# Transformer layer with band attention, gated linear attention, FFN and embedding gate

A Trainium2 kernel in Tile, and a series of changes to it. Each change is traced through the code, then its result is given.

The kernel keeps activations transposed, as 128-row feature tiles by 1056 tokens, and takes the tokens in three chunks of 352 columns. Each weight slab that `weights` loads and each activation that `product` reads is split into an F32R high part and its remainder, and `product` accumulates three matmuls per block into a one-bank `mm` tile. The band attention runs a three-step software pipeline over `work`: `probs` makes a softmax row tile, `transposed` turns it, and `third` multiplies it by the values; the gated linear attention, the feed-forward part and the norms follow. Scalar, vector and Pool instructions evacuate and split, DMAs spill intermediate tiles to DRAM, and Tile derives every semaphore from the tile accesses. Each tag has a fixed number of slots, so once all are taken a tile's first write waits until an earlier tile of its tag has had its last read.

## The inputs

The reference program's inputs, by name, type and shape:

~~~text
x_prompt: float32 [1, 1024, 1024]
x_sample: float32 [1, 32, 1024]
cache_attn_k: float32 [1, 1, 512, 8, 64]
cache_attn_v: float32 [1, 1, 512, 8, 64]
state_gla: float32 [1, 1, 4, 128, 256]
state_conv: float32 [1, 1, 2, 2816]
p_prompt: float32 [1, 1, 1024, 256]
p_sample: float32 [1, 1, 32, 256]
g_pre_mix: float32 [1, 1024]
w_in: float32 [1, 1024, 6672]
w_a2: float32 [1, 16, 512]
b_a2: float32 [1, 512]
g_gla: float32 [1, 1024]
rel_bias: float32 [1, 8, 257]
w_br_a: float32 [1, 1024, 1024]
w_br_b: float32 [1, 512, 1024]
w_out: float32 [1, 1024, 1024]
g_post_mix: float32 [1, 1024]
g_pre_ffn: float32 [1, 1024]
w_up: float32 [1, 1024, 5632]
conv_w: float32 [1, 3, 2816]
conv_b: float32 [1, 2816]
w_down: float32 [1, 2816, 1024]
g_post_ffn: float32 [1, 1024]
g_pre_ple: float32 [1, 1024]
w_ple_gate: float32 [1, 1024, 1024]
w_ple: float32 [1, 256, 1024]
g_post_ple: float32 [1, 1024]
~~~

## The kernel

This version passes the check below.

~~~python
import numpy as np
import concourse.bass as bass
import concourse.bacc as bacc
import concourse.tile as tile
from concourse import mybir
from concourse.bass_utils import run_bass_kernel_spmd
from concourse.masks import make_identity
F32 = mybir.dt.float32
F32R = mybir.dt.float32r
U8 = mybir.dt.uint8
AF = mybir.ActivationFunctionType
ALU = mybir.AluOpType
P = 128
D = 1024
KT = 8
NP = 1024
NS = 32
T = NP + NS
CW = 352
NC = 3
DFF = 2816
FT = 22
EPS = 1e-6
TAU = 16.0
NEG = -3.0e38
G_PRE_MIX, G_GLA, G_POST_MIX, G_PRE_FFN, G_POST_FFN, G_PRE_PLE, G_POST_PLE = range(0, 56, 8)
B_A2, CONV_W, CONV_B = 56, 60, 126
N_VEC = 148
Q0, K0, V0, R0, QB0, KB0, VB0, GA0, GB0 = 0, 4, 8, 16, 24, 28, 32, 36, 44
BAND_GATES = (0, 1, 1, 3)
GLA_GATES = (3, 3, 3, 2)
def emit(tc, a):
    nc = tc.nc
    ve, ac, po, pe, dma = nc.vector, nc.scalar, nc.gpsimd, nc.tensor, nc.sync
    uid = [0]
    def nm(s):
        uid[0] += 1
        return f"{s}_{uid[0]}"
    def pool(name, bufs=1, side="left"):
        return tc.alloc_tile_pool(name=name, bufs=bufs, side=side, reuse_waits="tile")
    def tl(p, shape, dt=F32, tag=None, bufs=None):
        tag = tag or nm("t")
        kw = {} if bufs is None else {"bufs": bufs}
        return p.tile(list(shape), dt, name=nm(tag), tag=tag, **kw)
    psum = tc.alloc_tile_pool(name="psum", bufs=1, space=bass.MemoryType.PSUM)
    dram = tc.alloc_tile_pool(name="dram", bufs=1, space=bass.MemoryType.DRAM)
    def ps_mm():
        return tl(psum, [P, 512], tag="mm", bufs=2)
    def ps_two():
        return tl(psum, [P, 2, 512], tag="two", bufs=2)
    def ps_one():
        return tl(psum, [P, 512], tag="one", bufs=2)
    cst = pool("cst")
    wp = pool("wp")
    ev = pool("ev")
    def evt():
        return tl(ev, [P, T], tag="ev", bufs=4)
    vec = tl(cst, [P, N_VEC], tag="vec")
    dma.dma_start(vec, a["vec"])
    onesM = tl(cst, [P, P], tag="onesM")
    po.memset(onesM, 1.0 / D)
    onesH = tl(cst, [P, P], tag="onesH")
    po.memset(onesH, 1.0 / 256)
    ident = tl(cst, [P, P], tag="ident")
    make_identity(nc, ident)
    rstds = [tl(cst, [P, CW], tag=f"rstd{c}") for c in range(NC)]
    def rstd(s, rows=P):
        c = s.start // CW
        return rstds[c][:rows, s.start - c * CW : s.stop - c * CW]
    convst = tl(cst, [P, FT, 2], tag="convst")
    dma.dma_start(convst, a["state_conv"])
    convo = tl(cst, [P, FT, 4], tag="convo")
    def col(i):
        return vec[:, i : i + 1]
    def weights(src, eng=po):
        raw = tl(wp, [P, KT, P], tag="raw", bufs=2)
        dma.dma_start(raw, src)
        hi = tl(wp, [P, KT, P], F32R, tag="whi", bufs=2)
        lo = tl(wp, [P, KT, P], F32R, tag="wlo", bufs=2)
        ac.activation(hi, raw, AF.Copy)
        eng.tensor_tensor(lo, raw, hi, op=ALU.subtract)
        return hi, lo
    def product(ps, hi, lo, blocks, xh, xl, first=True, last=True):
        n = len(blocks)
        for i, (b, kt) in enumerate(blocks):
            pe.matmul(ps, hi[:, b], xh(kt), start=(first and i == 0), stop=False)
            pe.matmul(ps, hi[:, b], xl(kt), start=False, stop=False)
            pe.matmul(ps, lo[:, b], xh(kt), start=False, stop=(last and i == n - 1))
    def split_hi_lo(hi, lo, src):
        ac.activation(hi, src, AF.Copy)
        ve.tensor_tensor(lo, src, hi, op=ALU.subtract)
    def log_exp():
        tc.keep_in_program_order(ac.preload_act_table_set("natural_log_exp_and_others"))
    def inv_rms(out, acc, ones, tmp):
        n = acc.shape[-1]
        ps = ps_one()[:, :n]
        pe.matmul(ps, ones, acc, start=True, stop=True)
        y0 = tl(tmp, [P, CW], tag="y0", bufs=2)[:, :n]
        t = tl(tmp, [P, CW], tag="y1", bufs=2)[:, :n]
        ac.activation(y0, ps, AF.Ln)
        ac.activation(y0, y0, AF.Exp, scale=-0.5)
        ve.tensor_tensor(t, y0, y0, op=ALU.mult)
        ve.scalar_tensor_tensor(t, t, -0.5, ps, op0=ALU.mult, op1=ALU.mult)
        ve.scalar_tensor_tensor(out, t, 1.5, y0, op0=ALU.add, op1=ALU.mult)
    def sum_squares(acc, i, src, eps_term, tmp, add=ve):
        n = src.shape[-1]
        if i == 0:
            ac.activation(acc, src, AF.Square)
            return
        sq = tl(tmp, [P, CW], tag="sq", bufs=3)[:, :n]
        ac.activation(sq, src, AF.Square)
        if i == 1:
            ve.scalar_tensor_tensor(acc, sq, eps_term, acc, op0=ALU.add, op1=ALU.add)
        else:
            add.tensor_tensor(acc, acc, sq, op=ALU.add)
    d_pl = tl(dram, [8, P, T], tag="d_pl")
    xp = pool("xp", side="right")
    pp = pool("pp", side="right")
    ph = tl(pp, [P, 2, T], F32R, tag="ph")
    pl = tl(pp, [P, 2, T], F32R, tag="pl")
    pin = [tl(pp, [P, T], tag="pin", bufs=2) for kt in range(2)]
    wple = [weights(a["w_ple"][0])]
    for kt in range(2):
        dma.dma_start(pin[kt], a["p"][kt])
        split_hi_lo(ph[:, kt], pl[:, kt], pin[kt])
    st = pool("st", side="right")
    xin = [tl(st, [P, T], tag="xin", bufs=4) for kt in range(KT)]
    for kt in range(4):
        dma.dma_start(xin[kt], a["x"][kt])
    wple.append(weights(a["w_ple"][1]))
    for kt in range(4, KT):
        dma.dma_start(xin[kt], a["x"][kt])
    for n in range(KT):
        hi, lo = wple[n // 4]
        z = tl(pp, [P, T], tag="zple", bufs=2)
        for c in range(NC):
            s = slice(c * CW, (c + 1) * CW)
            ps = ps_mm()[:, :CW]
            product(ps, hi, lo, [(2 * (n % 4) + k, k) for k in range(2)], lambda k: ph[:, k, s], lambda k: pl[:, k, s])
            ac.activation(z[:, s], ps, AF.Copy)
        dma.dma_start(d_pl[n], z)
    xh = tl(xp, [P, KT, T], F32R, tag="xh")
    xl = tl(xp, [P, KT, T], F32R, tag="xl")
    accx = tl(st, [P, T], tag="accx")
    for kt in range(KT):
        x = xin[kt]
        ac.activation(xh[:, kt], x, AF.Copy, scale=col(G_PRE_MIX + kt))
        ve.scalar_tensor_tensor(xl[:, kt], x, col(G_PRE_MIX + kt), xh[:, kt], op0=ALU.mult, op1=ALU.subtract)
        q = accx if kt == 0 else x
        if kt % 2:
            po.tensor_tensor(q, x, x, op=ALU.mult)
        else:
            ac.activation(q, x, AF.Square)
        if kt == 1:
            ve.scalar_tensor_tensor(accx, x, 8 * EPS, accx, op0=ALU.add, op1=ALU.add)
        elif kt > 1:
            ve.tensor_tensor(accx, accx, x, op=ALU.add)
    log_exp()
    for c in range(NC):
        s = slice(c * CW, (c + 1) * CW)
        inv_rms(rstd(s), accx[:, s], onesM, st)
    st.release()
    pp.release()
    def project(n, evac):
        hi, lo = weights(a["w_in"][n])
        for c in range(NC):
            s = slice(c * CW, (c + 1) * CW)
            ps = ps_mm()[:, :CW]
            product(ps, hi, lo, [(k, k) for k in range(KT)], lambda k: xh[:, k, s], lambda k: xl[:, k, s])
            evac(ps, s)
    def to_tile(t):
        return lambda ps, s: ve.tensor_tensor(t[:, s], ps, rstd(s), op=ALU.mult)
    d_ob = tl(dram, [4, P, T], tag="d_ob")
    bp = pool("bp")
    def band_project(hp):
        kf = tl(bp, [P, NP + 512 + NS], tag="kf")
        dma.dma_start(kf[:, NP : NP + 512], a["cache_k"][hp])
        def evac_k(ps, s):
            if s.stop <= NP:
                ve.tensor_tensor(kf[:, s], ps, rstd(s), op=ALU.mult)
            else:
                n = NP - s.start
                ve.tensor_tensor(kf[:, s.start : NP], ps[:, :n], rstd(slice(s.start, NP)), op=ALU.mult)
                ve.tensor_tensor(kf[:, NP + 512 :], ps[:, n:], rstd(slice(NP, T)), op=ALU.mult)
        qf, vf = evt(), evt()
        project(QB0 + hp, lambda ps, s: ve.scalar_tensor_tensor(qf[:, s], ps, 0.125, rstd(s), op0=ALU.mult, op1=ALU.mult))
        project(KB0 + hp, evac_k)
        project(VB0 + hp, to_tile(vf))
        dma.dma_start(a["o_kp"][hp], kf[:, 512:NP])
        dma.dma_start(a["o_ks"][hp], kf[:, NP + 512 :])
        dma.dma_start(a["o_vp"][hp], vf[:, 512:NP])
        dma.dma_start(a["o_vs"][hp], vf[:, NP:])
        vs = tl(bp, [P, 13, 2 * P], F32R, tag="vs")
        def split_v(j, n, src, rows):
            d = vs[:rows, j : j + n]
            ac.activation(d[:, :, 0:64], src[:, :, 0:64], AF.Copy)
            ac.activation(d[:, :, 192:256], src[:, :, 64:128], AF.Copy)
            ve.tensor_tensor(d[:, :, 64:128], src[:, :, 0:64], d[:, :, 0:64], op=ALU.subtract)
            ve.tensor_tensor(d[:, :, 128:192], src[:, :, 64:128], d[:, :, 192:256], op=ALU.subtract)
        for g in range(2):
            ps = ps_one()
            for j in range(4):
                pe.transpose(ps[:, j * P : (j + 1) * P], vf[:, (4 * g + j) * P : (4 * g + j + 1) * P], ident)
            split_v(4 * g, 4, ps.rearrange("p (j f) -> p j f", f=P), P)
        ps = ps_one()
        pe.transpose(ps[:NS, :P], vf[:, NP:], ident)
        split_v(12, 1, ps[:NS, :P].rearrange("p (j f) -> p j f", f=P), NS)
        cv = tl(bp, [P, 4, P], tag="cv")
        dma.dma_start(cv, a["cache_v"][hp])
        split_v(8, 4, cv, P)
        return qf, kf, vs
    def band_head(hp, hd, qf, kf, vs, ob):
        r = slice(64 * hd, 64 * hd + 64)
        o = slice(64 - 64 * hd, 128 - 64 * hd)
        qs = tl(bp, [P, T], F32R, tag="qs", bufs=2)
        ac.activation(qs[r], qf[r], AF.Copy)
        ve.tensor_tensor(qs[o], qf[r], qs[r], op=ALU.subtract)
        kh = tl(bp, [P, NP + 512 + NS], F32R, tag="kh", bufs=2)
        kl = tl(bp, [P, NP + 512 + NS], F32R, tag="kl", bufs=2)
        ac.activation(kh[r], kf[r], AF.Copy)
        ac.activation(kh[o], kf[r], AF.Copy)
        ve.tensor_tensor(kl[r], kf[r], kh[r], op=ALU.subtract)
        ve.tensor_copy(kl[o], kl[r])
        bias = tl(bp, [P, 640], tag="bias", bufs=2)
        dma.dma_start(bias, a["rel"][2 * hp + hd])
        po.memset(bias[64:128, 0:64], NEG)
        po.memset(bias[0:64, 576:640], NEG)
        def probs(q0, nq, k0, w, b0):
            ps = ps_two()
            h = 1 if w <= 512 else 2
            wh = w // h
            sc = ps[:nq, :h, :wh]
            for i in range(h):
                ks = slice(k0 + i * wh, k0 + (i + 1) * wh)
                pe.matmul(ps[:nq, i, :wh], qs[:, q0 : q0 + nq], kh[:, ks], start=True, stop=False)
                pe.matmul(ps[:nq, i, :wh], qs[:, q0 : q0 + nq], kl[:, ks], start=False, stop=True)
            s = tl(bp, [P, 640], tag="s", bufs=2)[:nq, :w]
            sv = s.rearrange("p (h w) -> p h w", h=h)
            bv = bias[:nq, b0 : b0 + w].rearrange("p (h w) -> p h w", h=h)
            sm = tl(bp, [P, 4], tag="sm", bufs=4)
            ve.tensor_tensor_reduce(sv, sc, bv, scale=-1.0, scalar=-NEG, op0=ALU.add, op1=ALU.min, accum_out=sm[:nq, 0:1])
            ac.activation(s, s, AF.Exp, scale=-1.0, bias=sm[:nq, 0:1], accum_out=sm[:nq, 1:2])
            ve.reciprocal(sm[:nq, 2:3], sm[:nq, 1:2])
            ve.tensor_scalar(s, s, sm[:nq, 2:3], None, op0=ALU.mult)
            return s
        def transposed(s, nq, w, ph, pl):
            nb = (w + P - 1) // P
            tp = ps_two()
            tv = tp.rearrange("p a (b q) -> p (a b) q", q=P)
            for b in range(nb):
                n = min(P, w - b * P)
                pe.transpose(tv[:n, b, :nq], s[:, b * P : b * P + n], ident[:nq, :nq])
            full = w // P
            ac.activation(ph[:, :full], tv[:, :full, :nq], AF.Copy)
            ve.tensor_tensor(pl[:, :full], tv[:, :full, :nq], ph[:, :full], op=ALU.subtract)
            if w % P:
                n = w % P
                ac.activation(ph[:n, full], tv[:n, full, :nq], AF.Copy)
                ve.tensor_tensor(pl[:n, full], tv[:n, full, :nq], ph[:n, full], op=ALU.subtract)
        def gather(ps, n, out):
            t = tl(bp, [P, 256], tag="ot", bufs=2)[r, :n]
            ac.activation(t, ps[o, :n], AF.Copy)
            ve.tensor_tensor(out, ps[r, :n], t, op=ALU.add)
        vd = slice(hd * P, hd * P + P)
        def pair(t):
            kb = max(0, 2 * t - 4)
            use = [range(max(0, 2 * t + j - 4), 2 * t + j + 1) for j in range(2)]
            got = {}
            def first(j):
                ka = use[j][0]
                w = len(use[j]) * P
                got[j] = probs((2 * t + j) * P, P, ka * P, w, 640 - w)
            def second(j):
                if j == 0:
                    got["h"] = tl(bp, [P, 6, 2, P], F32R, tag="pt", bufs=3)
                    got["l"] = tl(bp, [P, 6, 2, P], F32R, tag="pt", bufs=3)
                ks = slice(use[j][0] - kb, use[j][-1] + 1 - kb)
                transposed(got[j], P, len(use[j]) * P, got["h"][:, ks, j], got["l"][:, ks, j])
            def third():
                ps = ps_one()
                both = [k for k in use[0] if k in use[1]]
                work = [(k, 0, 2) for k in both]
                work += [(k, j, j + 1) for j in range(2) for k in use[j] if k not in both]
                for i, (k, j0, j1) in enumerate(work):
                    for x in "hl":
                        pe.matmul(ps[:, j0 * P : j1 * P], vs[:, k, vd], got[x][:, k - kb, j0:j1],
                                  start=(i == 0 and x == "h"), stop=(i == len(work) - 1 and x == "l"))
                gather(ps, 256, ob[r, 256 * t : 256 * t + 256])
            return [(lambda: first(0), lambda: second(0), None), (lambda: first(1), lambda: second(1), third)]
        def sample():
            got = {}
            def first():
                got["s"] = probs(NP, NS, NP, 512 + NS, 0)
            def second():
                got["h"] = tl(bp, [P, 6, 2, P], F32R, tag="pt", bufs=3)
                got["l"] = tl(bp, [P, 6, 2, P], F32R, tag="pt", bufs=3)
                transposed(got["s"], NS, 512 + NS, got["h"][:, :, 0, :NS], got["l"][:, :, 0, :NS])
            def third():
                ps = ps_one()
                for k in range(5):
                    n = P if k < 4 else NS
                    for x in "hl":
                        pe.matmul(ps[:, :NS], vs[:n, 8 + k, vd], got[x][:n, k, 0, :NS],
                                  start=(k == 0 and x == "h"), stop=(k == 4 and x == "l"))
                gather(ps, NS, ob[r, NP:])
            return [(first, second, third)]
        return [w for t in range(4) for w in pair(t)] + sample()
    d_ga = tl(dram, [8, P, T], tag="d_ga")
    d_gb = tl(dram, [8, P, T], tag="d_gb")
    todo_gates = [(n, w, d) for n in range(8) for w, d in ((GA0, d_ga), (GB0, d_gb))]
    def gates(cnt):
        for n, w0, dst in todo_gates[:cnt]:
            g = evt()
            project(w0 + n, to_tile(g))
            ac.activation(g, g, AF.Sigmoid)
            dma.dma_start(dst[n], g)
        del todo_gates[:cnt]
    for hp in range(4):
        qf, kf, vs = band_project(hp)
        ob = evt()
        work = band_head(hp, 0, qf, kf, vs, ob) + band_head(hp, 1, qf, kf, vs, ob)
        for i in range(len(work) + 2):
            if i < len(work):
                work[i][0]()
            if 1 <= i <= len(work):
                work[i - 1][1]()
            if i >= 2 and work[i - 2][2]:
                work[i - 2][2]()
        dma.dma_start(d_ob[hp], ob)
        gates(BAND_GATES[hp])
    bp.release()
    d_oa = tl(dram, [8, P, T], tag="d_oa")
    d_sr = tl(dram, [8, P, T], tag="d_sr")
    gp = pool("gp")
    alr = tl(gp, [16, T], tag="alr")
    wa2 = tl(gp, [16, 512], tag="wa2")
    dma.dma_start(wa2, a["w_a2"])
    war = tl(gp, [P, KT, 16], tag="war")
    dma.dma_start(war, a["w_alr"])
    was = tl(gp, [P, KT, 48], F32R, tag="was")
    zero = tl(gp, [P, KT, 16], tag="zero")
    po.memset(zero, 0.0)
    ve.tensor_copy(was[:, :, 16:32], zero)
    ve.tensor_copy(was[:, :, 0:16], war)
    ve.tensor_tensor(was[:, :, 32:48], war, was[:, :, 0:16], op=ALU.subtract)
    for c in range(NC):
        s = slice(c * CW, (c + 1) * CW)
        ps = ps_mm()[:48, :CW]
        for kt in range(KT):
            pe.matmul(ps, was[:, kt], xh[:, kt, s], start=(kt == 0), stop=False)
            pe.matmul(ps, was[:, kt], xl[:, kt, s], start=False, stop=(kt == KT - 1))
        ac.activation(alr[:, s], ps[32:48], AF.Copy)
        ve.tensor_tensor(alr[:, s], ps[0:16], alr[:, s], op=ALU.add)
        ve.tensor_tensor(alr[:, s], alr[:, s], rstd(s, 16), op=ALU.mult)
    masks = tl(gp, [P, 7, 64], U8, tag="masks")
    mf = tl(gp, [P, 64], tag="mf", bufs=2)
    for l in range(7):
        m = 1 << l
        mf = tl(gp, [P, 64], tag="mf", bufs=2)
        po.memset(mf, 1.0)
        v = mf.rearrange("p (n m) -> p n m", m=m)
        pat = [[-2 * m, 64 // m], [0, m]]
        po.affine_select(out=v, in_=v, pattern=pat, compare_op=ALU.is_ge, fill=0.0, base=0, channel_multiplier=1)
        pat = [[2 * m, 64 // m], [0, m]]
        po.affine_select(out=v, in_=v, pattern=pat, compare_op=ALU.is_ge, fill=0.0, base=m - 1, channel_multiplier=-1)
        ve.tensor_copy(masks[:, l], mf)
    eye = tl(gp, [P, P], U8, tag="eye")
    ve.tensor_copy(eye, ident)
    scores = []
    for i in range(2):
        scores.append(tl(gp, [P, P], tag=f"scores{i}"))
        po.memset(scores[i], 0.0)
    scores_s = tl(gp, [NS, NS], tag="scores_s")
    po.memset(scores_s, 0.0)
    SEGS = [(0, 256), (256, 256), (512, 256), (768, 288)]
    def blocks(t, m):
        return t.rearrange("p (n s) -> p n s", s=2 * m)
    def gla_project(h):
        q = tl(gp, [P, T], tag="q")
        k = tl(gp, [P, T], tag="k")
        vt = tl(gp, [P, 9, 256], tag="vt")
        project(Q0 + h, lambda ps, s: ve.scalar_tensor_tensor(q[:, s], ps, float(P ** -0.5), rstd(s), op0=ALU.mult, op1=ALU.mult))
        project(K0 + h, to_tile(k))
        vf = []
        for j in range(2):
            vf.append(evt())
            project(V0 + 2 * h + j, to_tile(vf[j]))
        for n in range(0, 9, 2):
            cnt = min(2, 9 - n)
            ps = ps_one()
            w = P if n < 8 else NS
            for i in range(cnt):
                for j in range(2):
                    pe.transpose(ps[:w, i * 256 + j * P : i * 256 + (j + 1) * P], vf[j][:, (n + i) * P : (n + i) * P + w], ident)
            ac.activation(vt[:w, n : n + cnt], ps[:w, : cnt * 256].rearrange("p (i v) -> p i v", v=256), AF.Copy)
        return q, k, vt
    def gla_rest(h):
        for j in range(2):
            r = evt()
            project(R0 + 2 * h + j, to_tile(r))
            ac.activation(r, r, AF.Silu)
            dma.dma_start(d_sr[2 * h + j], r)
    def gla_head(h, q, k, vt):
        b = tl(gp, [P, T], tag="b")
        ua, ub = tl(gp, [P, T], tag="ua"), tl(gp, [P, T], tag="ub")
        for c in range(NC):
            s = slice(c * CW, (c + 1) * CW)
            ps = ps_one()[:, :CW]
            pe.matmul(ps, wa2[:, h * P : (h + 1) * P], alr[:, s], start=True, stop=True)
            ac.activation(ua[:, s], ps, AF.Abs, bias=col(B_A2 + h))
            ve.tensor_scalar(ub[:, s], ps, col(B_A2 + h), 0.0, op0=ALU.add, op1=ALU.min)
        ac.activation(ua, ua, AF.Exp, scale=-1.0)
        ac.activation(ua, ua, AF.Ln, bias=1.0)
        for n in range(9):
            s = slice(n * P, min(T, n * P + P))
            ve.tensor_tensor_scan(b[:, s], ub[:, s], ua[:, s], 0.0, op0=ALU.add, op1=ALU.subtract)
        bl = tl(gp, [P, 9], tag="bl", bufs=2)
        ac.activation(bl[:, 0:8], b[:, 0:NP].rearrange("p (n s) -> p n s", s=P)[:, :, P - 1], AF.Exp, scale=1.0 / TAU)
        ac.activation(bl[:, 8:9], b[:, T - 1 : T], AF.Exp, scale=1.0 / TAU)
        bo, qo = blocks(b, 1), tl(gp, [P, T // 2], tag="qo")
        ve.tensor_tensor(qo, bo[:, :, 1], bo[:, :, 0], op=ALU.subtract)
        ac.activation(qo, qo, AF.Exp, scale=1.0 / TAU)
        ve.tensor_tensor(qo, qo, blocks(q, 1)[:, :, 1], op=ALU.mult)
        state = None
        for t0, nt in SEGS:
            x = tl(gp, [P, 8, 288], tag="x", bufs=2)
            for l in range(1, 7):
                m = 1 << l
                w = nt if 2 * m <= NS else 256
                d = tl(gp, [P, 288], tag="d", bufs=3)[:, :w]
                bv, dv, xv = blocks(b[:, t0 : t0 + w], m), blocks(d, m), blocks(x[:, l - 1, :w], m)
                ve.tensor_tensor(dv, bv, bv[:, :, m - 1 : m].to_broadcast([P, w // (2 * m), 2 * m]), op=ALU.subtract)
                ac.activation(dv[:, :, 0:m], dv[:, :, 0:m], AF.Exp, scale=-1.0 / TAU)
                ac.activation(dv[:, :, m:], dv[:, :, m:], AF.Exp, scale=1.0 / TAU)
                ve.tensor_tensor(xv[:, :, 0:m], dv[:, :, 0:m], blocks(k[:, t0 : t0 + w], m)[:, :, 0:m], op=ALU.mult)
                ve.tensor_tensor(xv[:, :, m:], dv[:, :, m:], blocks(q[:, t0 : t0 + w], m)[:, :, m:], op=ALU.mult)
            xk, xq = x[:, 6], x[:, 7]
            bv = b[:, t0 : t0 + 256].rearrange("p (n s) -> p n s", s=P)
            ve.tensor_tensor(xk[:, :256].rearrange("p (n s) -> p n s", s=P), bv[:, :, P - 1 : P].to_broadcast([P, 2, P]), bv, op=ALU.subtract)
            if nt > 256:
                ve.tensor_tensor(xk[:, 256:nt], b[:, T - 1 : T].to_broadcast([P, NS]), b[:, NP:T], op=ALU.subtract)
            ac.activation(xk[:, :nt], xk[:, :nt], AF.Exp, scale=1.0 / TAU)
            ve.tensor_tensor(xk[:, :nt], xk[:, :nt], k[:, t0 : t0 + nt], op=ALU.mult)
            ac.activation(xq[:, :nt], b[:, t0 : t0 + nt], AF.Exp, scale=1.0 / TAU)
            ve.tensor_tensor(xq[:, :nt], xq[:, :nt], q[:, t0 : t0 + nt], op=ALU.mult)
            ot = tl(gp, [P, 2, 288], tag="ot", bufs=2)
            for n in range(t0 // P, (t0 + nt + P - 1) // P):
                w = P if n < 8 else NS
                o0 = n * P - t0
                cs = slice(o0, o0 + w)
                top = 7 if n < 8 else 5
                sp = ps_two()
                for l in range(1, top):
                    m = 1 << l
                    pe.matmul(sp[:w, 0, 64 * (l - 1) : 64 * (l - 1) + w // 2], x[:, l - 1, cs], blocks(x[:, l - 1, cs], m)[:, :, m:], start=True, stop=True)
                pe.matmul(sp[:w, 1, 0:w], k[:, n * P : n * P + w], q[:, n * P : n * P + w], start=True, stop=True)
                pe.matmul(sp[:w, 1, P : P + w // 2], k[:, n * P : n * P + w], qo[:, n * 64 : n * 64 + w // 2], start=True, stop=True)
                sc = scores[n % 2] if n < 8 else scores_s
                ve.copy_predicated(sc, eye[:w, :w], sp[:w, 1, 0:w])
                for l in range(top):
                    m = 1 << l
                    src = sp[:w, 0, 64 * (l - 1) : 64 * (l - 1) + w // 2] if l else sp[:w, 1, P : P + w // 2]
                    ve.copy_predicated(blocks(sc, m)[:, :, m:], masks[:w, l, : w // 2].rearrange("p (n m) -> p n m", m=m), src.rearrange("p (n m) -> p n m", m=m))
                if n == 8:
                    state = tl(gp, [P, 256], tag="state", bufs=3)
                    dma.dma_start(state, a["state_gla"][h])
                ps = ps_one()
                for j in range(2):
                    f = slice(j * P, (j + 1) * P)
                    pe.matmul(ps[:, j * P : j * P + w], vt[:w, n, f], sc, start=True, stop=(n == 0))
                    if n:
                        pe.matmul(ps[:, j * P : j * P + w], state[:, f], xq[:, cs], start=False, stop=True)
                ac.activation(ot[:, :, cs], ps[:, :256].rearrange("p (j t) -> p j t", t=P)[:, :, :w], AF.Copy)
                kp = ps_one()
                pe.transpose(kp[:w, :P], xk[:, cs], ident)
                kt = tl(gp, [P, P], tag="kt", bufs=2)
                ac.activation(kt[:w], kp[:w, :P], AF.Copy)
                up = ps_one()[:, :256]
                pe.matmul(up, kt[:w], vt[:w, n], start=True, stop=True)
                new = tl(gp, [P, 256], tag="state", bufs=3)
                if n == 0:
                    ve.tensor_copy(new, up)
                else:
                    ve.scalar_tensor_tensor(new, state, bl[:, n : n + 1], up, op0=ALU.mult, op1=ALU.add)
                state = new
                if n == 7:
                    dma.dma_start(a["o_gp"][h], state)
                if n == 8:
                    dma.dma_start(a["o_gs"][h], state)
            sr = tl(gp, [P, 2, 288], tag="sr", bufs=2)
            dma.dma_start(sr[:, :, :nt], d_sr[2 * h : 2 * h + 2, :, t0 : t0 + nt].rearrange("j p t -> p j t"))
            sq = tl(gp, [P, 2, 288], tag="sq2")
            ac.activation(sq[:, :, :nt], ot[:, :, :nt], AF.Square)
            acc = tl(gp, [P, 288], tag="acc2")[:, :nt]
            ve.scalar_tensor_tensor(acc, sq[:, 0, :nt], 2 * EPS, sq[:, 1, :nt], op0=ALU.add, op1=ALU.add)
            rs = tl(gp, [P, 288], tag="rs2")[:, :nt]
            inv_rms(rs, acc, onesH, gp)
            for j in range(2):
                o = ot[:, j, :nt]
                ve.scalar_tensor_tensor(o, o, col(G_GLA + 2 * h + j), rs, op0=ALU.mult, op1=ALU.mult)
                ve.tensor_tensor(o, o, sr[:, j, :nt], op=ALU.mult)
            dma.dma_start(d_oa[2 * h : 2 * h + 2, :, t0 : t0 + nt].rearrange("j p t -> p j t"), ot[:, :, :nt])
    for h in range(4):
        q, k, vt = gla_project(h)
        gla_rest(h)
        gla_head(h, q, k, vt)
        gates(GLA_GATES[h])
    xp.release()
    bo = pool("bo", side="right")
    bh = tl(bo, [P, 4, T], F32R, tag="bh")
    bl = tl(bo, [P, 4, T], F32R, tag="bl")
    for kt in range(4):
        t = evt()
        dma.dma_start(t, d_ob[kt])
        split_hi_lo(bh[:, kt], bl[:, kt], t)
    d_tb = tl(dram, [8, P, T], tag="d_tb")
    for n2 in range(4):
        hi, lo = weights(a["w_br_b"][n2])
        for i in range(2):
            n = 2 * n2 + i
            g = evt()
            dma.dma_start(g, d_gb[n])
            for c in range(NC):
                s = slice(c * CW, (c + 1) * CW)
                ps = ps_mm()[:, :CW]
                product(ps, hi, lo, [(4 * i + k, k) for k in range(4)], lambda k: bh[:, k, s], lambda k: bl[:, k, s])
                ve.tensor_tensor(g[:, s], ps, g[:, s], op=ALU.mult)
            dma.dma_start(d_tb[n], g)
    bo.release()
    gp.release()
    op = pool("op")
    oh = tl(op, [P, KT, T], F32R, tag="oh")
    ol = tl(op, [P, KT, T], F32R, tag="ol")
    for kt in range(KT):
        t = evt()
        dma.dma_start(t, d_oa[kt])
        split_hi_lo(oh[:, kt], ol[:, kt], t)
    mp = pool("mp", side="right")
    mh = tl(mp, [P, KT, T], F32R, tag="mh")
    ml = tl(mp, [P, KT, T], F32R, tag="ml")
    for n in range(KT):
        hi, lo = weights(a["w_br_a"][n])
        g, t = evt(), evt()
        dma.dma_start(g, d_ga[n])
        dma.dma_start(t, d_tb[n])
        for c in range(NC):
            s = slice(c * CW, (c + 1) * CW)
            ps = ps_mm()[:, :CW]
            product(ps, hi, lo, [(k, k) for k in range(KT)], lambda k: oh[:, k, s], lambda k: ol[:, k, s])
            ve.tensor_tensor(g[:, s], ps, g[:, s], op=ALU.mult)
            ve.tensor_tensor(g[:, s], g[:, s], t[:, s], op=ALU.add)
            split_hi_lo(mh[:, n, s], ml[:, n, s], g[:, s])
    op.release()
    ev.release()
    def chunk(c):
        return slice(c * CW, (c + 1) * CW)
    def post_norm(c, z, acc, g, resid, keep, g_next, nh, nl, tmp):
        s = chunk(c)
        log_exp()
        rs = tl(tmp, [P, CW], tag="rs", bufs=2)
        inv_rms(rs, acc, onesM, tmp)
        acc2 = tl(tmp, [P, CW], tag="accn", bufs=2)
        for kt in range(KT):
            r = tl(tmp, [P, CW], tag="res", bufs=3)
            dma.dma_start(r, resid[kt, :, s])
            zz = z[:, kt]
            ve.scalar_tensor_tensor(zz, zz, col(g + kt), rs, op0=ALU.mult, op1=ALU.mult)
            ve.tensor_tensor(zz, zz, r, op=ALU.add)
            dma.dma_start(keep[kt, :, s], zz)
            if g_next is None:
                continue
            ac.activation(nh[:, kt, s], zz, AF.Copy, scale=col(g_next + kt))
            ve.scalar_tensor_tensor(nl[:, kt, s], zz, col(g_next + kt), nh[:, kt, s], op0=ALU.mult, op1=ALU.subtract)
            sum_squares(acc2, kt, zz, 8 * EPS, tmp, po)
        if g_next is not None:
            inv_rms(rstd(s), acc2, onesM, tmp)
    d_x1 = tl(dram, [8, P, T], tag="d_x1")
    d_x2 = tl(dram, [8, P, T], tag="d_x2")
    hp_ = pool("hp")
    hh = tl(hp_, [P, KT, T], F32R, tag="hh")
    hl = tl(hp_, [P, KT, T], F32R, tag="hl")
    zp = pool("zp")
    for cs in ((0,), (1,), (2,)):
        zs = {c: tl(zp, [P, KT, CW], tag="z", bufs=2) for c in cs}
        accs = {c: tl(zp, [P, CW], tag="accz", bufs=2) for c in cs}
        for n in range(KT):
            hi, lo = weights(a["w_out"][n], (po, ve)[n % 2])
            for c in cs:
                s = chunk(c)
                ps = ps_mm()[:, :CW]
                product(ps, hi, lo, [(k, k) for k in range(KT)], lambda k: mh[:, k, s], lambda k: ml[:, k, s])
                ac.activation(zs[c][:, n], ps, AF.Copy)
                sum_squares(accs[c], n, zs[c][:, n], 8 * EPS, zp)
        for c in cs:
            post_norm(c, zs[c], accs[c], G_POST_MIX, a["x"], d_x1, G_PRE_FFN, hh, hl, zp)
    zp.release()
    mp.release()
    yp = pool("yp")
    y = tl(yp, [P, KT, T], tag="y")
    up = pool("up", side="right")
    fp = pool("fp", side="right")
    GW = 2 + NP + 2 + NS
    def up_tile(f):
        gx = tl(fp, [P, GW], tag="gx", bufs=2)
        av = tl(fp, [P, T], tag="av", bufs=2)
        po.memset(gx[:, 0:2], 0.0)
        po.tensor_copy(gx[:, NP + 2 : NP + 4], convst[:, f])
        def evac_g(ps, s):
            if s.stop <= NP:
                ve.tensor_tensor(gx[:, s.start + 2 : s.stop + 2], ps, rstd(s), op=ALU.mult)
            else:
                n = NP - s.start
                ve.tensor_tensor(gx[:, s.start + 2 : NP + 2], ps[:, :n], rstd(slice(s.start, NP)), op=ALU.mult)
                ve.tensor_tensor(gx[:, NP + 4 :], ps[:, n:], rstd(slice(NP, T)), op=ALU.mult)
        w = [weights(a["w_up"][FT + f]), weights(a["w_up"][f])]
        order = [(0, 0), (0, 1), (0, 2), (1, 0), (1, 1), (1, 2)]
        if f == 0:
            order = [(0, 0), (0, 1), (1, 0), (1, 1), (0, 2), (1, 2)]
        for j, c in order:
            s = chunk(c)
            ps = ps_mm()[:, :CW]
            product(ps, w[j][0], w[j][1], [(k, k) for k in range(KT)], lambda k: hh[:, k, s], lambda k: hl[:, k, s])
            if j == 0:
                evac_g(ps, s)
            else:
                ve.tensor_tensor(av[:, s], ps, rstd(s), op=ALU.mult)
        gc = tl(fp, [P, GW - 2], tag="gc", bufs=1)
        L = GW - 2
        cw = [col(CONV_W + 3 * f + i) for i in range(3)]
        ac.activation(gc, gx[:, 0:L], AF.Identity, scale=cw[0], bias=col(CONV_B + f))
        ve.scalar_tensor_tensor(gc, gx[:, 1 : L + 1], cw[1], gc, op0=ALU.mult, op1=ALU.add)
        ve.scalar_tensor_tensor(gc, gx[:, 2 : L + 2], cw[2], gc, op0=ALU.mult, op1=ALU.add)
        po.tensor_copy(convo[:, f, 0:2], gx[:, NP : NP + 2])
        po.tensor_copy(convo[:, f, 2:4], gx[:, GW - 2 : GW])
        ac.activation(gc, gc, AF.Gelu_apprx_tanh)
        ve.tensor_tensor(av[:, 0:NP], gc[:, 0:NP], av[:, 0:NP], op=ALU.mult)
        ve.tensor_tensor(av[:, NP:T], gc[:, NP + 2 :], av[:, NP:T], op=ALU.mult)
        uh = tl(up, [P, T], F32R, tag="uh", bufs=5)
        ul = tl(up, [P, T], F32R, tag="ul", bufs=5)
        split_hi_lo(uh, ul, av)
        return uh, ul
    groups = [range(0, 2)] + [range(i, i + 4) for i in range(2, FT, 4)]
    todo = [f for g in groups for f in g]
    u = {}
    def down(gi, cs, post):
        g = groups[gi]
        nk = len(g)
        per = 2
        for n2 in range(KT // per):
            hi, lo = weights(a["w_down"][gi * 4 + n2])
            for i in range(per):
                n = per * n2 + i
                for c in cs:
                    s = chunk(c)
                    ps = ps_mm()[:, :CW]
                    product(ps, hi, lo, [(4 * i + 4 - nk + k, k) for k in range(nk)], lambda k: u[g[k]][0][:, s], lambda k: u[g[k]][1][:, s])
                    if gi == 0:
                        ac.activation(y[:, n, s], ps, AF.Copy)
                    else:
                        ve.tensor_tensor(y[:, n, s], y[:, n, s], ps, op=ALU.add)
                    if post is not None:
                        sum_squares(post[c], n, y[:, n, s], 8 * EPS, np_)
    u[0] = up_tile(0)
    for gi, g in enumerate(groups):
        for f in g[1:]:
            u[f] = up_tile(f)
        if gi + 1 < len(groups):
            u[groups[gi + 1][0]] = up_tile(groups[gi + 1][0])
            down(gi, (0, 1, 2), None)
    dma.dma_start(a["o_conv"], convo)
    fp.release()
    eh, el = hh, hl
    np_ = pool("np")
    accs = {c: tl(np_, [P, CW], tag=f"accy{c}") for c in range(NC)}
    for cs in ((0,), (1,), (2,)):
        down(len(groups) - 1, cs, accs)
        for c in cs:
            post_norm(c, y[:, :, chunk(c)], accs[c], G_POST_FFN, d_x1, d_x2, G_PRE_PLE, eh, el, np_)
    up.release()
    pp = pool("pp", side="right")
    for cs in ((0,), (1,), (2,)):
        accs = {c: tl(pp, [P, CW], tag="accp", bufs=2) for c in cs}
        for n in range(KT):
            hi, lo = weights(a["w_ple_gate"][n], (po, ve)[n % 2])
            for c in cs:
                s = chunk(c)
                ps = ps_mm()[:, :CW]
                product(ps, hi, lo, [(k, k) for k in range(KT)], lambda k: eh[:, k, s], lambda k: el[:, k, s])
                g = tl(pp, [P, CW], tag="gate", bufs=3)
                t = tl(pp, [P, CW], tag="plt", bufs=3)
                dma.dma_start(t, d_pl[n, :, s])
                ve.tensor_tensor(g, ps, rstd(s), op=ALU.mult)
                ac.activation(g, g, AF.Sigmoid)
                ve.tensor_tensor(y[:, n, s], t, g, op=ALU.mult)
                sum_squares(accs[c], n, y[:, n, s], 8 * EPS, pp)
        for c in cs:
            post_norm(c, y[:, :, chunk(c)], accs[c], G_POST_PLE, d_x2, a["y"], None, None, None, pp)
    pp.release()
    np_.release()
    yp.release()
    hp_.release()
    wp.release()
    cst.release()
    dram.release()
    psum.release()
def _slabs(w, cols):
    k = w.shape[0]
    out = np.stack([w[:, c : c + P].reshape(k // P, P, P).transpose(1, 0, 2) for c in cols])
    return np.ascontiguousarray(out)
def _packed(s, per):
    n, p, k, c = s.shape
    return np.ascontiguousarray(s.reshape(n // per, per, p, k, c).transpose(0, 2, 1, 3, 4).reshape(n // per, p, per * k, c))
def _tiles(v):
    return v.reshape(-1, P).T
def kernel(**inputs):
    i = {k: np.asarray(v) for k, v in inputs.items()}
    f = np.float32
    arr = {}
    x = np.concatenate([i["x_prompt"][0], i["x_sample"][0]], axis=0)
    arr["x"] = np.ascontiguousarray(x.T).reshape(KT, P, T)
    p = np.concatenate([i["p_prompt"][0, 0], i["p_sample"][0, 0]], axis=0)
    arr["p"] = np.ascontiguousarray(p.T).reshape(2, P, T)
    w_in = i["w_in"][0]
    cols = list(range(0, 3072, P)) + list(range(3088, 3088 + 3 * 512, P)) + list(range(4624, 6672, P))
    arr["w_in"] = _slabs(w_in, cols)
    arr["w_alr"] = np.ascontiguousarray(w_in[:, 3072:3088].reshape(KT, P, 16).transpose(1, 0, 2))
    arr["w_a2"] = np.ascontiguousarray(i["w_a2"][0])
    tiles8 = list(range(0, D, P))
    arr["w_br_a"] = _slabs(i["w_br_a"][0], tiles8)
    arr["w_br_b"] = _packed(_slabs(i["w_br_b"][0], tiles8), 2)
    arr["w_out"] = _slabs(i["w_out"][0], tiles8)
    arr["w_ple_gate"] = _slabs(i["w_ple_gate"][0], tiles8)
    arr["w_ple"] = _packed(_slabs(i["w_ple"][0], tiles8), 4)
    arr["w_up"] = _slabs(i["w_up"][0], list(range(0, 2 * DFF, P)))
    wd = np.concatenate([np.zeros((2 * P, D), f), i["w_down"][0]], axis=0)
    arr["w_down"] = np.concatenate([_packed(_slabs(wd[g * 512 : (g + 1) * 512], tiles8), 2) for g in range(6)], axis=0)
    conv_w = i["conv_w"][0].reshape(3, FT, P).transpose(2, 1, 0).reshape(P, 3 * FT)
    arr["vec"] = np.ascontiguousarray(np.concatenate(
        [_tiles(i[n][0]) for n in ("g_pre_mix", "g_gla", "g_post_mix", "g_pre_ffn", "g_post_ffn", "g_pre_ple", "g_post_ple")]
        + [_tiles(i["b_a2"][0]), conv_w, _tiles(i["conv_b"][0])], axis=1))
    arr["state_gla"] = np.ascontiguousarray(i["state_gla"][0, 0])
    arr["state_conv"] = np.ascontiguousarray(i["state_conv"][0, 0].reshape(2, FT, P).transpose(2, 1, 0))
    arr["cache_k"] = np.ascontiguousarray(i["cache_attn_k"][0, 0].reshape(512, 4, P).transpose(1, 2, 0))
    arr["cache_v"] = np.ascontiguousarray(i["cache_attn_v"][0, 0].reshape(4, P, 4, P).transpose(2, 1, 0, 3))
    at = np.clip(512 + np.arange(P)[:, None] - np.arange(640)[None, :], -128, 128) + 128
    arr["rel"] = np.ascontiguousarray(i["rel_bias"][0][:, at])
    outs = {
        "y": (KT, P, T), "o_kp": (4, P, 512), "o_vp": (4, P, 512), "o_ks": (4, P, NS), "o_vs": (4, P, NS),
        "o_gp": (4, P, 256), "o_gs": (4, P, 256), "o_conv": (P, FT, 4),
    }
    nc = bacc.Bacc("TRN2", target_bir_lowering=False, num_devices=1)
    a, feed = {}, {}
    for n, v in arr.items():
        feed[f"in_{n}"] = v
        a[n] = nc.dram_tensor(f"in_{n}", v.shape, mybir.dt.from_np(v.dtype), kind="ExternalInput").ap()
    for n, s in outs.items():
        a[n] = nc.dram_tensor(f"out_{n}", s, F32, kind="ExternalOutput").ap()
    with tile.TileContext(nc, schedule_with_timeline_sim=True) as tc:
        emit(tc, a)
    r = run_bass_kernel_spmd(nc, [feed], core_ids=[0]).results[0]
    o = {n: np.asarray(r[f"out_{n}"]) for n in outs}
    y = o["y"].reshape(D, T).T
    def rows(v):
        n = v.shape[-1]
        return np.ascontiguousarray(v.reshape(8, 64, n).transpose(2, 0, 1))[None, None]
    conv = o["o_conv"].transpose(2, 1, 0).reshape(4, DFF)
    return (
        np.ascontiguousarray(y[:NP])[None], np.ascontiguousarray(y[NP:])[None],
        rows(o["o_kp"]), rows(o["o_vp"]),
        o["o_gp"][None, None], np.ascontiguousarray(conv[0:2])[None, None],
        rows(o["o_ks"]), rows(o["o_vs"]),
        o["o_gs"][None, None], np.ascontiguousarray(conv[2:4])[None, None],
    )
~~~

## The check

Each version is built for the chip and then run in the instruction-level simulator with its race detector on. The run must end, and the outputs must be finite and agree with the reference within bounds. A version can fail by a data race (a PSUM bank conflict among them), a semaphore race, a deadlock, NaN or inf, wrong values, a read of memory that it has not written, or a refusal by the build. The simulator fills memory that was never written with NaN and refuses most reads of bytes that still belong to an earlier tile. Tile gives a tile its slot at its first write; tiles of one tag take their slots in the order in which the code first writes them, while other ready work may be reordered; a deadlock over slots is found when the kernel is built.

## Change 1, to the kernel above

~~~diff
--- before.py
+++ after.py
@@ -77,8 +77,9 @@
         dma.dma_start(raw, src)
         hi = tl(wp, [P, KT, P], F32R, tag="whi", bufs=2)
         lo = tl(wp, [P, KT, P], F32R, tag="wlo", bufs=2)
-        ac.activation(hi, raw, AF.Copy)
-        eng.tensor_tensor(lo, raw, hi, op=ALU.subtract)
+        with tc.high_priority():
+            ac.activation(hi, raw, AF.Copy)
+            eng.tensor_tensor(lo, raw, hi, op=ALU.subtract)
         return hi, lo
     def product(ps, hi, lo, blocks, xh, xl, first=True, last=True):
         n = len(blocks)
@@ -167,7 +168,8 @@
             s = slice(c * CW, (c + 1) * CW)
             ps = ps_mm()[:, :CW]
             product(ps, hi, lo, [(k, k) for k in range(KT)], lambda k: xh[:, k, s], lambda k: xl[:, k, s])
-            evac(ps, s)
+            with tc.high_priority():
+                evac(ps, s)
     def to_tile(t):
         return lambda ps, s: ve.tensor_tensor(t[:, s], ps, rstd(s), op=ALU.mult)
     d_ob = tl(dram, [4, P, T], tag="d_ob")
~~~

The change wraps the hi/lo split in `weights` and the `evac` call in `project` in `tc.high_priority()`. Two things are to be checked: whether the two slots each of `raw`, `whi` and `wlo` can still be freed and taken in code order once the splits are scheduled early, and whether each prioritized `evac` still follows its `product` and gets its destination slot without a circular wait.

`raw` is written by one DMA and read by the two wrapped instructions; `whi` and `wlo` are then read by `product`. At most two splits are live at any line: `wple` keeps two for its loop, `up_tile` makes two and uses both before it returns, and every other caller uses up one at a time. Priority only chooses among ready instructions, and each tag is first written in code order. A third split therefore waits only for reads that stand before it.

Each `evac` reads the `ps` that 24 matmuls write, 8 blocks times 3, and Tile tracks that dependency. While it waits for its destination it holds one of two `mm` slots. `kf` has one slot, freed by the previous `hp`'s output DMAs and `kh` and `kl` splits; `q` and `k` have one each, freed by the previous `gla_head`. Those steps take no `mm` tile, and the `mm` products of `gates` and `gla_rest` come earlier in tag order. The four `ev` slots cover `qf`, `vf`, `ob` and a gate tile. Each of these waits points backwards in the code, so they form no circle; `pt`'s wait for a later `third` is as before, and that `third` needs a `one` tile and no `mm` tile.

Verdict: it passes the check.

Result: the version passed the check.

## Change 2, on top of change 1

~~~diff
--- before.py
+++ after.py
@@ -245,20 +245,13 @@
             ve.reciprocal(sm[:nq, 2:3], sm[:nq, 1:2])
             ve.tensor_scalar(s, s, sm[:nq, 2:3], None, op0=ALU.mult)
             return s
-        def transposed(s, nq, w, ph, pl):
-            nb = (w + P - 1) // P
-            tp = ps_two()
-            tv = tp.rearrange("p a (b q) -> p (a b) q", q=P)
-            for b in range(nb):
-                n = min(P, w - b * P)
-                pe.transpose(tv[:n, b, :nq], s[:, b * P : b * P + n], ident[:nq, :nq])
-            full = w // P
-            ac.activation(ph[:, :full], tv[:, :full, :nq], AF.Copy)
-            ve.tensor_tensor(pl[:, :full], tv[:, :full, :nq], ph[:, :full], op=ALU.subtract)
-            if w % P:
-                n = w % P
-                ac.activation(ph[:n, full], tv[:n, full, :nq], AF.Copy)
-                ve.tensor_tensor(pl[:n, full], tv[:n, full, :nq], ph[:n, full], op=ALU.subtract)
+        def transposed(parts, nq, out):
+            tp = ps_one()
+            for i, (s, k0, n) in enumerate(parts):
+                pe.transpose(tp[:n, i * nq : (i + 1) * nq], s[:, k0 : k0 + n], ident[:nq, :nq])
+            tv = tp[: parts[0][2], : len(parts) * nq].rearrange("p (b q) -> p b q", q=nq)
+            ac.activation(out[0], tv, AF.Copy)
+            ve.tensor_tensor(out[1], tv, out[0], op=ALU.subtract)
         def gather(ps, n, out):
             t = tl(bp, [P, 256], tag="ot", bufs=2)[r, :n]
             ac.activation(t, ps[o, :n], AF.Copy)
@@ -274,10 +267,14 @@
                 got[j] = probs((2 * t + j) * P, P, ka * P, w, 640 - w)
             def second(j):
                 if j == 0:
-                    got["h"] = tl(bp, [P, 6, 2, P], F32R, tag="pt", bufs=3)
-                    got["l"] = tl(bp, [P, 6, 2, P], F32R, tag="pt", bufs=3)
-                ks = slice(use[j][0] - kb, use[j][-1] + 1 - kb)
-                transposed(got[j], P, len(use[j]) * P, got["h"][:, ks, j], got["l"][:, ks, j])
+                    got["h"] = tl(bp, [P, 6, 2, P], F32R, tag="pt", bufs=4)
+                    got["l"] = tl(bp, [P, 6, 2, P], F32R, tag="pt", bufs=4)
+                n = min(4, len(use[j]))
+                k0 = use[j][0] - kb
+                transposed([(got[j], b * P, P) for b in range(n)], P, [got[x][:, k0 : k0 + n, j] for x in "hl"])
+                if j == 1 and len(use[1]) == 5:
+                    both = [got[x].rearrange("p k j q -> p (k j) q")[:, 8:12:3] for x in "hl"]
+                    transposed([(got[0], 4 * P, P), (got[1], 4 * P, P)], P, both)
             def third():
                 ps = ps_one()
                 both = [k for k in use[0] if k in use[1]]
@@ -294,9 +291,10 @@
             def first():
                 got["s"] = probs(NP, NS, NP, 512 + NS, 0)
             def second():
-                got["h"] = tl(bp, [P, 6, 2, P], F32R, tag="pt", bufs=3)
-                got["l"] = tl(bp, [P, 6, 2, P], F32R, tag="pt", bufs=3)
-                transposed(got["s"], NS, 512 + NS, got["h"][:, :, 0, :NS], got["l"][:, :, 0, :NS])
+                got["h"] = tl(bp, [P, 6, 2, P], F32R, tag="pt", bufs=4)
+                got["l"] = tl(bp, [P, 6, 2, P], F32R, tag="pt", bufs=4)
+                transposed([(got["s"], b * P, P) for b in range(4)], NS, [got[x][:, :4, 0, :NS] for x in "hl"])
+                transposed([(got["s"], 4 * P, NS)], NS, [got[x][:NS, 4:5, 0, :NS] for x in "hl"])
             def third():
                 ps = ps_one()
                 for k in range(5):
~~~

The change rewrites `transposed` to work in one-bank `ps_one` tiles, defers a pair's fifth score blocks to one joint call, and gives `pt` four slots. Two things are to be checked: whether the `[:, 8:12:3]` view names exactly the blocks that `third` reads for those scores, and whether `got[0]` keeps its `s` slot until the deferred transpose without blocking the next `probs`.

For `t` of 2 and 3 both score ranges hold five blocks. The four-block calls write slots 0 to 3 at `j` 0 and slots 1 to 4 at `j` 1. Flattened as `(k j)`, `[:, 8:12:3]` is indices 8 and 11: slot 4 at `j` 0 and slot 5 at `j` 1, in the order of the two parts. `third` reads slots 1 to 4 at both `j`, slot 0 at `j` 0 and slot 5 at `j` 1, the same ten blocks. Four transposes fill 512 fp32 columns, one bank; the Trainium skill's PSUM page allows this packing because nothing accumulates.

Counted from its head's first item, `got[0]` is item `2t` of `work`, and its joint transpose stands at `i = 2t + 2`, behind `first` of item `2t + 2`. With two `s` slots that item's `ve.tensor_tensor_reduce` waits for the joint call. The joint call needs `got[1]`, which owns the other slot, a `one` tile, and `pt` tiles already written. The waiting `probs` holds a `two` tile, which `transposed` no longer uses. Four `pt` slots hold two pairs' `h` and `l`, so the wait ends.

Verdict: it passes the check.

Result: the version passed the check.

## Change 3, on top of change 2

~~~diff
--- before.py
+++ after.py
@@ -236,7 +236,7 @@
                 ks = slice(k0 + i * wh, k0 + (i + 1) * wh)
                 pe.matmul(ps[:nq, i, :wh], qs[:, q0 : q0 + nq], kh[:, ks], start=True, stop=False)
                 pe.matmul(ps[:nq, i, :wh], qs[:, q0 : q0 + nq], kl[:, ks], start=False, stop=True)
-            s = tl(bp, [P, 640], tag="s", bufs=2)[:nq, :w]
+            s = tl(bp, [P, 640], tag="s", bufs=3)[:nq, :w]
             sv = s.rearrange("p (h w) -> p h w", h=h)
             bv = bias[:nq, b0 : b0 + w].rearrange("p (h w) -> p h w", h=h)
             sm = tl(bp, [P, 4], tag="sm", bufs=4)
~~~

The change raises the slot count of the score tile `s` in `probs` from two to three. Two things are to be checked: whether the `bp` pool with the larger `s` still fits in SBUF beside the other live pools, and whether the slot rotation of `s` keeps `got[0]` intact until the joint transpose in `second` has read it.

`s` is `[P, 640]` in fp32, 2,560 bytes per partition and slot. In the version it starts from, the live pools take 6,912 (`cst`), 24,576 (`wp`), 16,896 (`ev`), 67,584 (`xp`) and 92,160 (`bp`, four `pt` slots of 6,144 included), 208,128 bytes together. The third slot makes it 210,688. The Trainium skill's SBUF page leaves about 208 KiB usable per partition, so the pool fits.

In the first head (the second repeats it nine items later), item `n` of `work` first writes its `s` at `i = n`. The joint transpose of pair `t` reads items `2t` and `2t + 1` at `i = 2t + 2`, just after `first` of item `2t + 2`. That item takes the slot of item `2t - 1`, whose last read is `second` at `i = 2t`. The slot of item `2t` goes to item `2t + 3`, which is first written at `i = 2t + 3`, behind the joint transpose in the code.

Each new `s` thus replaces a tile whose reads all stand earlier, and Tile makes the new first write wait for them. `got[0]` is intact when it is read.

Verdict: it passes the check.

Result: the version passed the check.

## Change 4, on top of change 2

~~~diff
--- before.py
+++ after.py
@@ -236,7 +236,7 @@
                 ks = slice(k0 + i * wh, k0 + (i + 1) * wh)
                 pe.matmul(ps[:nq, i, :wh], qs[:, q0 : q0 + nq], kh[:, ks], start=True, stop=False)
                 pe.matmul(ps[:nq, i, :wh], qs[:, q0 : q0 + nq], kl[:, ks], start=False, stop=True)
-            s = tl(bp, [P, 640], tag="s", bufs=2)[:nq, :w]
+            s = tl(bp, [P, 640], tag="s", bufs=3)[:nq, :w]
             sv = s.rearrange("p (h w) -> p h w", h=h)
             bv = bias[:nq, b0 : b0 + w].rearrange("p (h w) -> p h w", h=h)
             sm = tl(bp, [P, 4], tag="sm", bufs=4)
@@ -267,8 +267,8 @@
                 got[j] = probs((2 * t + j) * P, P, ka * P, w, 640 - w)
             def second(j):
                 if j == 0:
-                    got["h"] = tl(bp, [P, 6, 2, P], F32R, tag="pt", bufs=4)
-                    got["l"] = tl(bp, [P, 6, 2, P], F32R, tag="pt", bufs=4)
+                    got["h"] = tl(bp, [P, 6, 2, P], F32R, tag="pt", bufs=3)
+                    got["l"] = tl(bp, [P, 6, 2, P], F32R, tag="pt", bufs=3)
                 n = min(4, len(use[j]))
                 k0 = use[j][0] - kb
                 transposed([(got[j], b * P, P) for b in range(n)], P, [got[x][:, k0 : k0 + n, j] for x in "hl"])
@@ -291,8 +291,8 @@
             def first():
                 got["s"] = probs(NP, NS, NP, 512 + NS, 0)
             def second():
-                got["h"] = tl(bp, [P, 6, 2, P], F32R, tag="pt", bufs=4)
-                got["l"] = tl(bp, [P, 6, 2, P], F32R, tag="pt", bufs=4)
+                got["h"] = tl(bp, [P, 6, 2, P], F32R, tag="pt", bufs=3)
+                got["l"] = tl(bp, [P, 6, 2, P], F32R, tag="pt", bufs=3)
                 transposed([(got["s"], b * P, P) for b in range(4)], NS, [got[x][:, :4, 0, :NS] for x in "hl"])
                 transposed([(got["s"], 4 * P, NS)], NS, [got[x][:NS, 4:5, 0, :NS] for x in "hl"])
             def third():
~~~

The change raises the slots of `s` from two to three and lowers those of `pt` from four to three. Two things are to be checked: whether `third` can get its `ps_one` slot and free the earlier `pt` tiles while the next pair's `transposed` waits to write `got["l"]`, and whether `got[0]` keeps its `s` slot until the joint transpose has read it.

At each `i`, `second` of item `i - 1` stands before `third` of item `i - 2`, so a new `h` and `l` are wanted while the previous pair's two `pt` tiles await their `third`. With three slots the new `h` gets the last one and the new `l` none. Between pairs, `second(0)` makes one `transposed` call, so one `one` tile is stuck and `third` takes the other.

The sample, item 8, calls `transposed` twice at `i = 9`. The first call's `one` tile waits for its subtraction into `l`, which has no slot. The second call's transpose takes the other `one` tile, and its subtraction writes the same `l`. Pair 3's `third` comes next in tag order, and its `pe.matmul` finds both `one` slots held. Only that `third` frees pair 3's `h` and `l`: `l` waits for `third`, `third` for a `one` tile, both `one` tiles for `l`.

`got[0]` is safe: item `2t + 2` takes the slot of item `2t - 1`. That does not open the circle.

Verdict: it deadlocks.

Result: the version deadlocked.

~~~text
DeadlockException: Deadlock detected!
Tile cv_414_2377 (needed by I-2378, InstDMACopy from kernel.py::211) is waiting for a slot of tag 'cv' of pool 'bp' (bufs=1); all of that tag's slots are held by cv_254_1494.
Tile kf_389_2091 (needed by I-2092, InstDMACopy from kernel.py::179) is waiting for a slot of tag 'kf' of pool 'bp' (bufs=1); all of that tag's slots are held by kf_229_1208.
Tile vs_250_1469 (needed by I-1496, InstActivation from kernel.py::198) is waiting for a slot of tag 'vs' of pool 'bp' (bufs=1); all of that tag's slots are held by vs_97_673.
Tile bias_263_1523 (needed by I-1524, InstDMACopy from kernel.py::227) is waiting for a slot of tag 'bias' of pool 'bp' (bufs=2); all of that tag's slots are held by bias_110_727, bias_259_1510.
[cut]
~~~
